# A change to a kernel

A Trainium2 kernel in raw Bass. Each change is traced through the code before it is run; then its result is given, and at the end why.

## The inputs

From the reference program:

~~~python
D_MODEL = 1024
BATCH = 1
SEQ = 1024
DEPTH = 2
DEC_BATCH = 8
DEC_SEQ = 8
PAST_LEN = 512
PAGE_SIZE = 128
N_META = 16
BLOCK = 128
N_EVEN = (DEPTH + 1) // 2
N_ODD = DEPTH // 2
H_A = 8
DH_A = 64
W_A = H_A * DH_A
SB_BIAS_LO = 5.0
SB_BIAS_HI = 9.0
H_B = 8
DH_B = 64
W_B = H_B * DH_B
R_DECAY = 64
R_ICLR = 64
R_GATE = 128
B_COLS = 3 * W_B + R_DECAY + R_ICLR + R_GATE
AB_COLS = 3 * W_A + B_COLS
H_C = 4
DK_C = 128
DV_C = 256
QK_C = H_C * DK_C
V_C = H_C * DV_C
CONV_W = 4
C_COLS = 2 * QK_C + V_C + 2 * H_C + V_C
D_FF = math.ceil(8 * D_MODEL / 3 / 256) * 256
RMS_EPS = 1e-6
GN_EPS = 64e-5
kernel_name = 'sb_rwkv7_mlstm_hybrid_step'
~~~

The reference program's inputs, by name, type and shape:

~~~text
x_prompt: float32 [1, 1024, 1024]
x_sample: float32 [8, 8, 1024]
cache_k: float32 [1, 40, 128, 8, 64]
cache_v: float32 [1, 40, 128, 8, 64]
page_table: int32 [8, 4]
state_wkv: float32 [1, 8, 8, 64, 64]
state_shift: float32 [1, 8, 1792]
state_mlstm_c: float32 [1, 8, 4, 128, 256]
state_mlstm_n: float32 [1, 8, 4, 128]
state_mlstm_m: float32 [1, 8, 4]
state_conv: float32 [1, 8, 3, 1024]
meta_tokens: float32 [16, 1024]
g_mix_pre: float32 [2, 1024]
g_mix_post: float32 [2, 1024]
g_ffn_pre: float32 [2, 1024]
g_ffn_post: float32 [2, 1024]
w_in_ab: float32 [1, 1024, 3328]
w_out_ab: float32 [1, 1024, 1024]
sb_bias: float32 [1, 8]
rwkv_mu: float32 [1, 1792]
rwkv_w0: float32 [1, 512]
rwkv_w_decay_up: float32 [1, 64, 512]
rwkv_a0: float32 [1, 512]
rwkv_w_iclr_up: float32 [1, 64, 512]
rwkv_w_gate_up: float32 [1, 128, 512]
rwkv_k_k: float32 [1, 512]
rwkv_k_a: float32 [1, 512]
rwkv_r_k: float32 [1, 512]
rwkv_ln_w: float32 [1, 512]
rwkv_ln_b: float32 [1, 512]
w_in_c: float32 [1, 1024, 3080]
conv_w: float32 [1, 4, 1024]
conv_b: float32 [1, 1024]
mlstm_b_i: float32 [1, 4]
mlstm_b_f: float32 [1, 4]
mlstm_norm_w: float32 [1, 1024]
w_out_c: float32 [1, 1024, 1024]
w_ffn_gate: float32 [2, 1024, 2816]
w_ffn_up: float32 [2, 1024, 2816]
w_ffn_down: float32 [2, 2816, 1024]
~~~

## The kernel

This version passes the check below. Parts that the changes do not touch are left out, as marked.

~~~python
# ... lines 1 to 4 stand in the diff
ALU = mybir.AluOpType
ACT = mybir.ActivationFunctionType
F32 = mybir.dt.float32
F32R = mybir.dt.float32r
I32 = mybir.dt.int32
ds = bass.ds
P = 128
D_MODEL = 1024
KT = D_MODEL // P
N_META, SEQ = 16, 1024
TP = N_META + SEQ
NSEQ, LSEQ = 8, 8
TS = NSEQ * LSEQ
T = TP + TS
NCH = 3
CW = T // NCH
NH, DH = 8, 64
NPAIR = NH // 2
# ... lines 23 to 34 left out
class Stage:
# ... lines 36 to 59 left out
    def pool_dma_sem(self, name):
        return self.nc.alloc_semaphore(name=f"{self.name}_{name}")
# ... lines 62 to 76 left out
def part_waits(engine, parted):
    engine.sem_inc(parted, 1)
# ... lines 79 to 161 left out
class Operand:
# ... lines 163 to 186 left out
    def parts_on_act(self, act):
        plain = self.gain is None
        if not plain:
            act.wait_ge(self.eps_set, 1)
            for ch in range(NCH):
                act.wait_ge(self.summed, ch + 1)
                act.activation(self.rstd[:, chunk(ch)], self.banks(ch), ACT.Ln, bias=self.eps[:, 0:1],
# ... lines 194 to 233 left out
class Sums:
# ... lines 235 to 247 left out
    def on_act(self, act):
        act.wait_ge(self.eps_set, 1)
        for ch in range(NCH):
            at = self.rstd[:, chunk(ch)]
            if self.by is None:
                act.wait_ge(self.summed, ch + 1)
                act.activation(at, self.banks(ch), ACT.Ln, bias=self.eps[:, 0:1], scale=1.0 / D_MODEL
# ... lines 255 to 257 left out
            else:
                act.wait_ge(self.weighed, 2 * ch + 2)
                t = self.by[:, ch, :]
                act.activation(t, t, ACT.Ln, bias=self.eps[:, 0:1], scale=1.0 / D_MODEL).then_inc(self.log_done, 1)
# ... lines 262 to 275 left out
class Added:
# ... lines 277 to 287 left out
    def on_act(self, act, between):
# ... lines 289 to 291 left out
        def root(ch):
            at = self.rstd[:, chunk(ch)]
            act.wait_ge(self.summed, ch + 1)
            act.activation(at, self.bank, ACT.Ln, bias=self.eps[:, 0:1], scale=1.0 / D_MODEL).then_inc(self.log_done, 1)
# ... lines 296 to 347 left out
def project_added(nc, name, c, x, w, n_tiles, store, edge, width):
    n = n_tiles // 2
    ends = slice(TP - LSEQ, T)
    with Stage(nc, name) as s:
# ... lines 352 to 358 left out
        stored = [s.pool_dma_sem(f"stored{p}") for p in range(2)]
# ... lines 360 to 458 left out
def project_heads(nc, name, c, hi, lo, w, mix, rstd, move=None):
    n = KT // 2
    with Stage(nc, name) as s:
# ... lines 462 to 486 left out
        def _(act):
# ... lines 488 to 493 left out
            def copy_out(u):
# ... lines 495 to 497 left out
                for ch in range(NCH):
                    act.wait_ge(unit_done[p], i * 3 + (ch + 1))
                    act.activation(mix[:, u, chunk(ch)], ps[:, p, ch, 0:CW], ACT.Copy).then_inc(copied[p], 1)
# ... lines 501 to 505 left out
            for k in range(KT):
                act.activation(hi[:, k, :], mix[:, k, :], ACT.Copy).then_inc(x_hi_done, 1)
# ... lines 508 to 516 left out
        def _(dve):
# ... lines 518 to 530 left out
            for k in range(KT):
                dve.wait_ge(x_hi_done, k + 1)
                dve.tensor_tensor(lo[:, k, :], mix[:, k, :], hi[:, k, :].bitcast(F32), ALU.subtract
# ... lines 534 to 881 left out
def project_and_prepare(nc, c, a, o, x, xT, x_dram, qk_out, prep, edge, shift_in, carry, mix):
# ... lines 883 to 912 left out
    with Stage(nc, "ab") as s:
# ... lines 914 to 926 left out
        log_w, iclr, gate, cum = (mix[:, k, :] for k in range(4))
# ... lines 928 to 936 left out
        k_stored, stored = s.pool_dma_sem("k_stored"), s.pool_dma_sem("stored")
# ... lines 938 to 975 left out
        def _(pool):
# ... lines 977 to 983 left out
            def tokens(kv, src, i):
# ... lines 985 to 991 left out
            for i in range(NPAIR):
                pool.wait_ge(act_done, ACTS("gate2", i))
                store(prepared(5, 1, i), mix[:, 2:3, :])
# ... lines 995 to 1001 left out
                tokens("k", k_tok, i)
# ... lines 1003 to 1005 left out
                tokens("v", v_tok, i)
# ... lines 1007 to 1085 left out
        def _(act):
# ... lines 1087 to 1105 left out
            def tokens(i, name, dst):
# ... lines 1107 to 1130 left out
            with act.Fori(0, NPAIR) as i:
# ... lines 1132 to 1134 left out
                for ch in range(NCH):
                    copy_out(nth(i, 0), 0, ch)
                    evict(i, f"decay{ch}", log_w, ACT.Sigmoid, bias=par[:, W0, :])
# ... lines 1138 to 1140 left out
                for ch in range(NCH):
                    copy_out(nth(i, 1), 1, ch)
                    evict(i, f"iclr{ch}", iclr, ACT.Sigmoid, bias=par[:, A0, :])
# ... lines 1144 to 1167 left out
                for ch in range(NCH):
                    copy_out(nth(i, 4), 0, ch)
                    tokens(i, f"kT{ch}", k_tok)
# ... lines 1171 to 1173 left out
                for ch in range(NCH):
                    copy_out(nth(i, 5), 1, ch)
                    tokens(i, f"vT{ch}", v_tok)
        @block.vector
        def _(dve):
# ... lines 1179 to 1215 left out
            with dve.Fori(0, NPAIR) as i:
                g2 = mix[:, ds(i + NPAIR, 1), :]
# ... lines 1218 to 1260 left out
                                              op0=ALU.mult, op1=ALU.mult))
                dve.wait_ge(dve_done, DVE("kk_unit", i))
                step(dve.scalar_tensor_tensor(out=be_ka[:, 0, :], in0=al_ro[:, 0, :], scalar=-1.0, in1=iclr,
                                              op0=ALU.mult, op1=ALU.mult))
                dve.wait_ge(dve_done, DVE("be_base", i))
                step(dve.tensor_tensor(al_ro[:, 0, :], al_ro[:, 0, :], log_w, ALU.mult))
                step(dve.tensor_tensor(be_ka[:, 0, :], be_ka[:, 0, :], cum, ALU.mult))
                mine = carry[:, ds(i, 1), :]
                e_of = small_e[:, :].unsqueeze(1)
                step(dve.tensor_tensor(mine[:, :, 0:7], e_of[:, :, E_AT:E_AT + 7], e_of[:, :, M_AT + 1:M_AT + 8], ALU.mult))
                step(dve.tensor_tensor(mine[:, :, 7:8], e_of[:, :, EM_AT:EM_AT + 1], e_of[:, :, M_AT:M_AT + 1], ALU.mult))
                step(dve.tensor_copy(mine[:, :, 8:17], e_of[:, :, E_AT + 7:E_AT + 16]))
                split(nth(i, 6), 0)
                for ch in range(NCH):
                    dve.wait_ge(pe_done, PE(f"bonus{ch}", i))
                    step(dve.tensor_tensor(g2[:, :, chunk(ch)], extra[:, 1:2, in_bank], raw[:, 2:3, chunk(ch)], ALU.mult))
# ... lines 1277 to 1283 stand in the diff
        q_diag = s.sb("q_diag", [P, NPAIR, NSEQ, 2, LSEQ])
        WIN = 2 * NH * LSEQ
        q_pad, w_pad = s.sb("q_pad", [P, NPAIR, NSEQ * WIN + 16]), s.sb("w_pad", [P, NSEQ, NPAIR * P + 16])
        q_flat = q_pad[:, :, :].rearrange("p k n -> p (k n)")
        w_flat = w_pad[:, :, :].rearrange("p b n -> p (b n)")
        v_sb = s.sb("v_new", [TS, NH * DH])
        bias8, bias_row = s.sb("bias8", [P, NH]), s.sb("bias_row", [P, NSEQ, NH, LSEQ])
        table = s.sb("table", [1, NSEQ * N_PAGES], I32)
        k_page, v_page = s.sb("k_page", [P, 2, NSEQ, NH * DH]), s.sb("v_page", [P, 2, NSEQ, NH * DH])
        kT = s.sb("kT", [P, 2, NPAIR, P])
        z, e = s.sb("z", [P, W]), s.sb("e", [P, W])
        soft, later, w = s.sb("soft", [P, W]), s.sb("later", [P, W]), s.sb("w", [P, W])
        z_ps = s.ctx.enter_context(nc.psum_tensor("atts_z_ps", [P, 2, W], F32))
        sum_ps = s.ctx.enter_context(nc.psum_tensor("atts_sum_ps", [P, W], F32))
        out_ps = s.ctx.enter_context(nc.psum_tensor("atts_out_ps", [P, NPAIR, NSEQ, 2, LSEQ], F32))
        t_ps = s.ctx.enter_context(nc.psum_tensor("atts_t_ps", [P, 2, NPAIR, P], F32))
# ... lines 1300 to 1305 stand in the diff
            s.sem(n) for n in ("z_mm", "z_scaled", "z_capped", "exp_done", "log_done", "sp_max"))
        sums_mm, later_done, w_done, att_done, pv_mm = (s.sem(n) for n in
                                                        ("sums_mm", "later_done", "w_done", "att_done", "pv_mm"))
        sp_masked, att_masked, out_done, parted = (s.sem(n) for n in ("sp_masked", "att_masked", "out_done", "parted"))
        block = s.block()
        seq_mask = c["same_seq_earlier"][:, :].rearrange("k (b t) -> k b t", t=LSEQ)
        @block.sync
        def _(sp):
            sp.dma_start(table[:, :], page_table.rearrange("(o b) n -> o (b n)", o=1)).then_inc(table_in, 16)
            for x, row in ((q, 0), (k_new, NPAIR)):
                sp.dma_start(x[:, :, :], proj[row * P:(row + NPAIR) * P, TP:].rearrange("(k p) t -> p k t", p=P)
                             ).then_inc(inputs, 16)
            sp.dma_start(v_sb[:, :], v_new).then_inc(inputs, 16)
            sp.dma_start(bias8[:, :], bias[0:1, :].to_broadcast([P, NH])).then_inc(inputs, 16)
            sp.wait_ge(table_in, 16)
            def page(j, b):
                return ds(sp.value_load(table[0:1, ds((b + 1) * N_PAGES - 1 - j, 1)], min_val=0,
                                        max_val=cache_k.shape[0] - 1), 1)
            with sp.Fori(0, N_PAGES // 2) as i:
                for slot in range(2):
                    sp.wait_ge(kT_done, i * (2 * NSEQ) + (slot + 1) * NSEQ)
                    part_waits(sp, parted)
                    for b in range(NSEQ):
                        sp.dma_start(k_page[:, slot, b, :],
                                     cache_k[page(i * 2 + slot, b)].rearrange("o t h d -> (o t) (h d)")
                                     ).then_inc(k_in[slot][b], 16)
                    sp.wait_ge(pv_mm, i * 2 + (slot + 1))
                    part_waits(sp, parted)
                    for b in range(NSEQ):
                        sp.dma_start(v_page[:, slot, b, :],
                                     cache_v[page(i * 2 + slot, b)].rearrange("o t h d -> (o t) (h d)")
                                     ).then_inc(v_in[slot][b], 16)
        @block.gpsimd
        def _(pool):
            pool.memset(q_diag[:, :, :, :, :], 0.0).then_inc(q_zero, 1)
# ... lines 1341 to 1346 stand in the diff
                pe.wait_ge(sp_max, n + 1)
                if not later_too:
                    pe.wait_ge(sp_masked, NH)
                if later_too:
                    pe.wait_ge(w_done, n)
                mm = pe.matmul(sum_ps[0:keys, :], c["neg_tri"][0:keys, 0:keys], soft[0:keys, :], start=True,
                               stop=not later_too)
                if later_too:
                    pe.wait_ge(later_done, n)
                    mm = pe.matmul(sum_ps[0:keys, :], c["neg_ones"][:, 0:keys], later[:, :], start=False, stop=True)
                mm.then_inc(sums_mm, 1)
            pe.sem_inc(pv_mm, 1)
            pe.wait_ge(inputs, 64)
            pe.wait_ge(q_set, 2)
            for hp in range(NPAIR):
                mm = pe.matmul(z_ps[0:TS, 1, :].rearrange("k (b c) -> k b c", b=NSEQ)[:, :, hp * 16:hp * 16 + 16],
                               k_new[:, hp, :], q_diag[:, hp, :, :, :].rearrange("p b h t -> p b (h t)"),
# ... lines 1364 to 1409 left out
        def _(dve):
# ... lines 1411 to 1436 left out
            dve.wait_ge(pads_zero, 1)
# ... lines 1438 to 1459 left out
            for hh in range(2):
                rows = slice(64 * hh, 64 * hh + 64)
                dve.tensor_copy(mix[rows, 0:NPAIR, TP:].rearrange("p k (b t) -> p k b t", t=LSEQ),
                                out_ps[rows, :, :, hh, :]).then_inc(out_done, 1)
        @block.scalar
        def _(act):
            load_exp_ln(nc, act)
            act.sem_inc(kT_done, 2 * NSEQ)
            def weights(n, keys):
                act.wait_ge(z_capped, n + 1)
                act.activation(e[0:keys, :], e[0:keys, :], ACT.Exp).then_inc(exp_done, 1)
                act.wait_ge(exp_done, n + 1)
                act.activation(e[0:keys, :], e[0:keys, :], ACT.Ln, bias=1.0).then_inc(log_done, 1)
                act.wait_ge(w_done, n + 1)
                if keys < P:
                    act.activation(w[0:keys, :], w[0:keys, :], ACT.Exp).then_inc(att_done, 1)
                else:
                    act.activation(w_pad[:, :, 0:NPAIR * P].rearrange("k b (p n) -> k b p n", n=P)[:, :, :, 0:16],
                                   w[:, :].rearrange("k (b p n) -> k b p n", b=NSEQ, n=16), ACT.Exp).then_inc(att_done, 1)
            def copies(i):
                for b in range(NSEQ):
                    act.wait_ge(turned, i * NSEQ + (b + 1))
# ... lines 1482 to 1487 stand in the diff
BLOCK = 16
LEVELS = (4, 5, 6)
def level_masks(pool, levels, made):
    for k, l in enumerate(LEVELS):
        size = 2 << l
        half = size // 2
        m = levels[:, k, :].rearrange("t (b s) -> t b s", s=size)
        pool.memset(m, 1.0).then_inc(made, 1)
        pool.wait_ge(made, 4 * k + 1)
        pool.affine_select(out=m, in_=m, compare_op=ALU.is_ge, fill=0.0, base=0,
                           pattern=[[-size, P // size], [0, size]], channel_multiplier=1).then_inc(made, 1)
        pool.wait_ge(made, 4 * k + 2)
        pool.affine_select(out=m, in_=m, compare_op=ALU.is_ge, fill=0.0, base=half - 1,
                           pattern=[[size, P // size], [0, size]], channel_multiplier=-1).then_inc(made, 1)
        pool.wait_ge(made, 4 * k + 3)
        pool.memset(m[:, :, 0:half], 0.0).then_inc(made, 1)
def dense(dram):
    return dram[:, 0:P * P].rearrange("q (t s) -> t q s", s=P)
def diagonal(dram):
# ... lines 1507 to 1513 stand in the diff
    if part == 0:
        engine.memset(blocks[:, 0:BLOCK * BLOCK:BLOCK + 1], 1.0).then_inc(done, 1)
    for k in BLOCK_PARTS[part]:
        rows = BLOCK - 1 - k
        of = scratch[:, 0:rows * k].rearrange("z (i j) -> z i j", j=k)
        engine.wait_ge(done, n + 2 * k - 1)
        engine.tensor_tensor(of, z[:, k + 1:BLOCK, k:k + 1].to_broadcast([BLOCKS, rows, k]),
                             z[:, k:k + 1, 0:k].to_broadcast([BLOCKS, rows, k]), ALU.mult).then_inc(done, 1)
        engine.wait_ge(done, n + 2 * k)
        engine.tensor_tensor(z[:, k + 1:BLOCK, 0:k], z[:, k + 1:BLOCK, 0:k], of, ALU.add).then_inc(done, 1)
    if part == len(BLOCK_PARTS) - 1:
        engine.wait_ge(done, n + BLOCK_OPS - 1)
        engine.tensor_copy(turned.rearrange("z (i j) -> z i j", j=BLOCK), z.rearrange("z i j -> z j i")).then_inc(done, 1)
BLOCKS = 4 * P // BLOCK
def weave(plan, *streams):
    for which in plan:
        next(streams[which])
def attention_and_rwkv(nc, c, a, o, qk_in, v_tokens, bias, prep, carry, mix, strict_d, t_d, u_d):
# ... lines 1532 to 1535 left out
    levels_of = [(), LEVELS, LEVELS, LEVELS, LEVELS] * NPAIR
    problems = [[(N, hh) for N in tiles for hh in range(2)] for tiles in groups]
    group_of = {N: g for g, tiles in enumerate(groups) for N in tiles}
    tile_order = [N for tiles in groups for N in tiles]
    previous = dict(zip(tile_order[1:], tile_order))
    rows_of = [r for _, r in TILES] * NPAIR
    col_of = [slice(at, at + r) for at, r in TILES] * NPAIR
    def halves(g):
        return len(problems[g]) // 2
    def pair_of(N):
        return N // NT
    def is_sample(N):
        return N % NT == SAMPLE
    def alike(g):
        tiles = groups[g]
        if rows_of[tiles[0]] == rows_of[tiles[-1]]:
            return [(0, 2 * len(tiles), tiles[0])]
        return [(2 * k, 2 * k + 2, N) for k, N in enumerate(tiles)]
    def part_of(g, h):
# ... lines 1555 to 1568 stand in the diff
        for k in range(max(len(inverse), len(tiles))):
            for items in inverse[k:k + 1] + tiles[k:k + 1] + blocks[k:k + 1]:
                r_steps += items
    r_steps = [("st_in", 0, 0), ("st_in", 0, 1)] + r_steps
    SPACING = 3
    def spread(at, items):
        for item in items:
            r_steps.insert(at, item)
            at = min(at + SPACING, len(r_steps))
    for i in range(NPAIR):
        r_steps.insert(r_steps.index(("x", NT * i + SAMPLE)) - SPACING, ("seq", NT * i + SAMPLE))
        sample_out = [("states_out", i, k) for k in range(2)] + [("state_saved", i)]
        if i + 1 < NPAIR:
            sample_out += [("st_in", i + 1, k) for k in range(2)]
        spread(r_steps.index(("s", NT * i + SAMPLE)) + SPACING, sample_out)
        post = [("mean", i, ch) for ch in range(NCH)] + [("sq", i)] + [("var", i, ch) for ch in range(NCH)]
        at = r_steps.index(("s", NT * i + LAST)) + 1
        spread(at, post[:1] + [("state_out", i)] + post[1:] + [("rstd", i), ("fin", i)])
    G = 512
    steps = []
    blocks = [(N_META + G, 8), (N_META, 4)]
    for i in range(NPAIR):
        for hh in range(2):
            for q0, top in blocks:
                for kt in range(top, -1, -1):
                    lo = max(0, N_META + P * (kt - 1) - q0) if kt else 0
                    steps.append((i, hh, q0, G, kt, lo, kt > 0 and N_META + P * (kt - 1) >= q0, kt == 0))
            steps.append((i, hh, 0, N_META, 0, 0, True, True))
    NS = len(steps)
    PAIR_STEPS = NS // NPAIR
    HEAD_STEPS = PAIR_STEPS // 2
    first = [n == 0 or steps[n - 1][7] for n in range(NS)]
    diag_at = [sum(st[6] for st in steps[:n]) for n in range(NS)]
# ... lines 1602 to 1612 stand in the diff
    for item in r_steps:
        kind = item[0]
        if kind == "gather":
            g = item[1]
            pe_n += [f"m{g}.{q}" for q in range(len(problems[g]))]
            dve_n += [f"m{g}.{q}" for q in range(len(problems[g]))]
        elif kind == "tokens":
            g = item[1]
            pe_n += [f"tok{N}" for N in groups[g]]
            act_n += [f"tok{N}" for N in groups[g]]
        elif kind == "strict":
            g = item[1]
            pe_n += [f"n0{g}", f"n{g}"]
            dve_n += [f"n{g}.{z}" for z in range(len(alike(g)))]
        elif kind == "p":
            _, g, l = item
            pe_n += [f"p{g}.{l}.{h}" for h in range(halves(g))]
# ... lines 1630 to 1634 left out
        elif kind in ("x", "sa"):
# ... lines 1636 to 1638 left out
            if is_sample(N) and kind == "sa":
# ... lines 1640 to 1649 left out
        elif kind == "st_in":
            pe_n += [f"st_in{item[1]}.{item[2]}"]
            dve_n += [f"st_in{item[1]}.{item[2]}"]
        elif kind == "state_out":
            pe_n += [f"state_out{item[1]}"]
            act_n += [f"state_out{item[1]}.{hh}" for hh in range(2)]
        elif kind == "mean":
            pe_n += [f"mean{item[1]}.{item[2]}"]
# ... lines 1658 to 1660 left out
        elif kind == "var":
            pe_n += [f"var{item[1]}.{item[2]}"]
# ... lines 1663 to 1667 left out
        elif kind == "states_out":
            pe_n += [f"states_out{item[1]}.{item[2]}"]
            dve_n += [f"states_out{item[1]}.{item[2]}.{hh}" for hh in range(2)]
    PE, ACTS, DVE = Steps(*pe_n), Steps(*act_n), Steps(*dve_n)
    def last_of(what, g):
        return f"{what}{g}.{levels_of[g][-1]}.{halves(g) - 1}"
# ... lines 1674 to 1677 left out
    with Stage(nc, "mixers") as s:
# ... lines 1679 to 1687 left out
        nn, p1 = s.sb("nn", [P, 2, 4, P]), s.sb("p1", [P, 4, P])
        blocks, turned = s.sb("blocks", [BLOCKS, BLOCK * BLOCK]), s.sb("turned", [BLOCKS, BLOCK * BLOCK])
        share = s.sb("share", [BLOCKS, BLOCK * BLOCK // 4])
# ... lines 1691 to 1707 left out
        sp_, later, w = s.sb("sp", [P, 2, G]), s.sb("later", [P, 3, G]), s.sb("w", [P, 2, G])
# ... lines 1709 to 1718 left out
        parted, levels_made = s.sem("parted"), s.sem("levels_made")
        empty, strict_out, blocks_in = s.sem("empty"), s.sem("strict_out"), s.sem("blocks_in")
        blocks_done, blocks_out, tu_in = s.sem("blocks_done"), s.sem("blocks_out"), s.sem("tu_in")
        prep_in, gate_loaded, state_in = s.sems("prep_in", 2), s.sem("gate_loaded"), s.sem("state_in")
        state_stored, states_stored = s.pool_dma_sem("state_stored"), s.pool_dma_sem("states_stored")
# ... lines 1724 to 1733 left out
        def _(sp):
            with nc.allow_non_contiguous_dma("a column of gains"):
                sp.dma_start(ln_w[:, :], a["rwkv_ln_w"][0].rearrange("(k p) -> p k", p=P)).then_inc(once_in, 16)
            sp.dma_start(bias8[:, :], bias[0:1, :].to_broadcast([P, NH])).then_inc(bias_in, 16)
# ... lines 1738 to 1751 left out
            def load_prep(i):
                sp.dma_start(be_ka[:, i % 2, :, :], prepared(i, 2, 2)).then_inc(prep_in[i % 2], 16)
                sp.dma_start(al_ro[:, i % 2, :, :], prepared(i, 0, 2)).then_inc(prep_in[i % 2], 16)
                sp.dma_start(v_feat[:, i % 2:i % 2 + 1, :], prepared(i, 4, 1)).then_inc(prep_in[i % 2], 16)
            def load_gate(i):
                sp.dma_start(gate[:, :].unsqueeze(1), prepared(i, 5, 1)).then_inc(gate_loaded, 16)
            def load_states(i):
                for hh in range(2):
                    sp.dma_start(state_sq[pair(hh), :, pair(hh)],
                                 a["state_wkv"][0][:, 2 * i + hh:2 * i + hh + 1].rearrange("b o v k -> v (b o) k")
                                 ).then_inc(state_in, 16)
            def strict_blocks(g):
# ... lines 1764 to 1767 left out
                sp.dma_start(dense(strict_d), nn[:, g % 2, :, :]).then_inc(strict_out, 16)
                if g:
                    sp.wait_ge(blocks_out, 32 * g)
                sp.wait_ge(strict_out, 16 * (g + 1))
                part_waits(sp, parted)
                sp.dma_start(blocks.rearrange("z (i j) -> z i j", j=BLOCK), diagonal(strict_d)).then_inc(blocks_in, 16)
            def inverse_blocks(g):
                if g:
                    sp.wait_ge(tu_in, 32 * g)
                sp.wait_ge(blocks_done, BLOCK_OPS * (g + 1))
                part_waits(sp, parted)
                for dram, of in ((t_d, blocks), (u_d, turned)):
                    sp.dma_start(diagonal(dram), of.rearrange("z (i j) -> z i j", j=BLOCK)).then_inc(blocks_out, 16)
                if g >= 2:
                    sp.wait_ge(pe_done, PE(f"sa{groups[g - 2][-1]}"))
                sp.wait_ge(blocks_out, 32 * (g + 1))
# ... lines 1784 to 1803 stand in the diff
                    if kind == "strict":
                        strict_blocks(item[1])
                    elif kind == "block" and item[2] == last_part:
                        inverse_blocks(item[1])
                    elif kind == "st_in" and item[2] == 1 and item[1] + 1 < NPAIR:
                        sp.wait_ge(pe_done, PE(f"st_in{item[1]}.1"))
                        part_waits(sp, parted)
                        load_states(item[1] + 1)
                    elif kind == "y" and item[1] % NT == LAST and pair_of(item[1]) + 2 < NPAIR:
                        sp.wait_ge(pe_done, PE(f"y{item[1]}"))
                        part_waits(sp, parted)
                        load_prep(pair_of(item[1]) + 2)
                    elif kind == "fin" and item[1] + 1 < NPAIR:
                        sp.wait_ge(dve_done, DVE(f"gated{item[1]}"))
                        part_waits(sp, parted)
                        load_gate(item[1] + 1)
                    yield
            def attention_steps():
                for t, part in s_steps:
# ... lines 1823 to 1837 left out
        def _(pool):
            pool.memset(nn[:, :, :, :], 0.0).then_inc(empty, 1)
            pool.memset(state_sq[:, :, :], 0.0).then_inc(once_zero, 1)
            pool.memset(al_seq_all[:, :], 0.0).then_inc(once_zero, 1)
            for hh in range(2):
                pool.wait_ge(once_zero, 2 + hh)
                pool.memset(k_in[pair(1 - hh), hh, :], 0.0).then_inc(once_zero, 1)
            pool.wait_ge(once_zero, 4)
            for k, m in enumerate(("up_to", "earlier", "up_to")):
                pool.tensor_copy(masks[:, k, :], c[m][:, :]).then_inc(once_zero, 1)
                pool.tensor_copy(s_masks[:, k, :], c["same_seq_" + m][:, :]).then_inc(once_zero, 1)
            level_masks(pool, levels, levels_made)
            def rwkv_steps():
                for item in r_steps:
                    if item[0] == "block":
                        if item[2] == 0:
                            pool.wait_ge(blocks_in, 16 * (item[1] + 1))
                            part_waits(pool, parted)
                        invert_blocks(pool, blocks, turned, share, blocks_done, item[1], item[2])
                    elif item[0] == "mean" and item[2] == 0:
                        i = item[1]
                        pool.wait_ge(act_done, ACTS(f"state_out{i}.1"))
                        part_waits(pool, parted)
                        for hh in range(2):
                            pool.dma_start(o["wkv_prompt"][0, 0, 2 * i + hh], state_o[pair(hh), :]
                                           ).then_inc(state_stored, 16)
                    elif item[0] == "state_saved":
                        i = item[1]
                        pool.wait_ge(dve_done, DVE(f"states_out{i}.1.1"))
                        part_waits(pool, parted)
                        for hh in range(2):
                            pool.dma_start(o["wkv_sample"][0][:, 2 * i + hh].rearrange("b v k -> v b k"),
                                           states_o[pair(hh), :, :]).then_inc(states_stored, 16)
                    yield
            def mask(n, x, ready, masked_x):
                pool.wait_ge(ready, n + 1)
                keys, lo, width, k0 = shape(n)
                pool.tensor_tensor(x[0:keys, lo:lo + keys], x[0:keys, lo:lo + keys], c["earlier"][0:keys, 0:keys],
                                   ALU.mult).then_inc(masked_x, 1)
            def attention_steps():
                for t, part in s_steps:
# ... lines 1879 to 1908 left out
        def _(pe):
# ... lines 1910 to 1920 left out
            def gather(g):
# ... lines 1922 to 1935 left out
            def strict(g):
# ... lines 1937 to 1941 left out
                if g >= 2 and levels_of[g - 2]:
# ... lines 1943 to 1953 left out
            def tokens(g):
                if g and levels_of[g - 1]:
# ... lines 1956 to 1964 left out
            def half_products(g, l):
                slot = g % 2
                for h, N in enumerate(groups[g]):
# ... lines 1968 to 1974 left out
                    for q in (2 * h, 2 * h + 1):
                        mm = pe.matmul(ps[0:L, B_M + h, (q % 2) * P:(q % 2) * P + L], nn[0:L, slot, q, 0:L],
# ... lines 1977 to 2016 left out
            def sa_step(N, g, slot, k, L):
                pe.wait_ge(act_done, ACTS(f"x{N}"))
                if levels_of[g]:
# ... lines 2020 to 2027 left out
            def y_step(N, slot, k, L, cn):
# ... lines 2029 to 2031 left out
                pe.wait_ge(act_done, ACTS(f"sa{N}"))
# ... lines 2033 to 2067 left out
            def rwkv_steps():
                last_use = []
                for item in r_steps:
                    kind = item[0]
                    if kind == "strict":
                        strict(item[1])
                    elif kind == "gather":
                        gather(item[1])
                    elif kind == "tokens":
                        tokens(item[1])
# ... lines 2078 to 2081 left out
                    elif kind in ("x", "sa", "y", "s"):
# ... lines 2083 to 2087 left out
                        elif kind == "sa":
# ... lines 2089 to 2093 left out
                    elif kind == "st_in":
# ... lines 2095 to 2100 left out
                        last_use = [(DVE, f"st_in{i}.{k}")]
                    elif kind == "state_out":
# ... lines 2103 to 2107 left out
                        last_use = [(ACTS, f"state_out{i}.1")]
                    elif kind == "states_out":
# ... lines 2110 to 2116 left out
                        last_use = [(DVE, f"states_out{i}.{k}.1")]
                    elif kind in ("mean", "var"):
                        _, i, ch = item
                        post_bank(last_use)
                        pe.wait_ge(act_done, ACTS(f"y{NT * i + LAST}" if kind == "mean" else f"sq{i}"))
                        part_waits(pe, parted)
                        src = y[:, i % 2, :] if kind == "mean" else tmp
                        pe.matmul(post_ps[:, in_bank], c["pair_ones"][:, :], src[:, chunk(ch)], start=True, stop=True
                                  ).then_inc(pe_done, 1)
                        last_use = [(DVE, f"centre{i}.{ch}") if kind == "mean" else (ACTS, f"ln{i}.{ch}")]
# ... lines 2127 to 2182 left out
            def attention_steps():
                for t, part in s_steps:
# ... lines 2185 to 2195 left out
        def _(act):
# ... lines 2197 to 2201 left out
            def rwkv_steps():
                for item in r_steps:
                    kind = item[0]
                    if kind == "tokens":
# ... lines 2206 to 2219 left out
                    elif kind == "sa":
                        N = item[1]
                        L = rows_of[N]
                        act.wait_ge(pe_done, PE(f"sa{N}"))
# ... lines 2224 to 2233 left out
                    elif kind == "state_out":
                        i = item[1]
                        act.wait_ge(pe_done, PE(f"state_out{i}"))
# ... lines 2237 to 2246 left out
                    elif kind == "var":
                        _, i, ch = item
                        act.wait_ge(pe_done, PE(f"var{i}.{ch}"))
                        step(act.activation(tmp[:, chunk(ch)], post_ps[:, in_bank], ACT.Ln, bias=gn_eps[:, :],
# ... lines 2251 to 2256 left out
            def attention_steps():
                for t, part in s_steps:
                    if part == 0 and t < NS:
# ... lines 2260 to 2264 left out
                        act.activation(zs[0:keys, t % 3, lo:width], att[0:keys, ZL, lo:width], ACT.Identity,
                                       scale=DH ** -0.5, bias=bias8[0:keys, head:head + 1]).then_inc(z_scaled, 1)
                    if part == 1 and t < NS:
# ... lines 2268 to 2272 left out
                        act.activation(x, x, ACT.Ln, bias=1.0).then_inc(log_done, 1)
# ... lines 2274 to 2282 left out
        def _(dve):
            def step(ins):
                ins.then_inc(dve_done, 1)
            def gather(g):
# ... lines 2287 to 2295 left out
            def strict(g):
                if g >= 2:
                    dve.wait_ge(strict_out, 16 * (g - 1))
                    if levels_of[g - 2]:
                        dve.wait_ge(pe_done, PE(last_of("p", g - 2)))
                dve.wait_ge(pe_done, PE(f"n{g}"))
                for q0, q1, N in alike(g):
                    L, q_n = rows_of[N], q1 - q0
                    mask = c["same_seq_later_row"] if is_sample(N) else c["later_row"]
                    step(dve.tensor_tensor(nn[0:L, g % 2, q0:q1, 0:L],
# ... lines 2306 to 2328 left out
            def next_state(N):
# ... lines 2330 to 2335 left out
                    dve.wait_ge(dve_done, DVE(f"s_add{N}"))
                    step(dve.tensor_tensor(states[:, :, :], states[:, :, :],
                                           carry[:, i, 9:17].unsqueeze(2).to_broadcast([P, NSEQ, P]), ALU.mult))
                    return
                scale = carry[:, i, 7:8] if n == 0 else carry[:, i, 8:9] if n == LAST else carry[:, i, n - 1:n]
                if n == 0:
                    if i:
                        dve.wait_ge(pe_done, PE(f"state_out{i - 1}"))
                    moved_in = ps[:, B_X, S_AT:S_AT + P]
                else:
                    step(dve.tensor_tensor(state[:, :], ps[:, B_X, S_AT:S_AT + P], state[:, :], ALU.add))
                    dve.wait_ge(dve_done, DVE(f"s_add{N}"))
                    moved_in = state[:, :]
                step(dve.scalar_tensor_tensor(out=state[:, :], in0=moved_in, scalar=scale, in1=c["pair_ones"][:, :],
                                              op0=ALU.mult, op1=ALU.mult))
            dve.sem_inc(dve_done, 1)
            dve.memset(gn_eps[:, :], GN_EPS).then_inc(once_done, 1)
# ... lines 2353 to 2359 stand in the diff
                    kind = item[0]
                    if kind == "gather":
                        gather(item[1])
                    elif kind == "strict":
                        strict(item[1])
                    elif kind == "p":
                        off_diagonal(item[1], item[2])
                    elif kind == "d":
                        level(item[1], item[2])
                    elif kind == "seq":
                        N = item[1]
                        i, g = pair_of(N), group_of[N]
                        if i:
                            dve.wait_ge(pe_done, PE(f"s{N - NT}"))
                        else:
                            dve.wait_ge(prep_in[0], 48)
                        step(dve.tensor_copy(al_seq_diag, al_ro[:, i % 2, 0, TP:T].rearrange("p (b t) -> p b t", t=LSEQ)))
                        dve.wait_ge(act_done, ACTS(f"tok{N}"))
                        per_seq(v_seq, tok[0:TS, g % 2, groups[g].index(N), 2, :])
                    elif kind == "sa" and is_sample(item[1]):
                        dve.wait_ge(act_done, ACTS(f"sa{item[1]}"))
# ... lines 2381 to 2383 left out
                    elif kind == "st_in":
                        _, i, k = item
                        dve.wait_ge(pe_done, PE(f"st_in{i}.{k}"))
                        if i:
                            dve.wait_ge(pe_done, PE(f"states_out{i - 1}.1"))
                        step(dve.tensor_copy(states[:, 4 * k:4 * k + 4, :],
                                             post_ps[:, :].rearrange("k (b v) -> k b v", v=P)))
                    elif kind == "mean":
                        _, i, ch = item
                        dve.wait_ge(pe_done, PE(f"mean{i}.{ch}"))
                        step(dve.scalar_tensor_tensor(out=y[:, i % 2, chunk(ch)], in0=post_ps[:, in_bank], scalar=-1.0 / DH,
                                                      in1=y[:, i % 2, chunk(ch)], op0=ALU.mult, op1=ALU.add))
                    elif kind == "fin":
# ... lines 2397 to 2399 left out
                        dve.wait_ge(pe_done, PE(f"var{i}.2"))
# ... lines 2401 to 2406 left out
                        step(dve.tensor_tensor(mix[:, i + NPAIR, :], yi, mix[:, i + NPAIR, :], ALU.add))
                    elif kind == "states_out":
                        _, i, k = item
                        dve.wait_ge(pe_done, PE(f"states_out{i}.{k}"))
# ... lines 2411 to 2416 left out
            def attention_steps():
                for t, part in s_steps:
                    if part == 0 and 0 <= t - 5 < NS and steps[t - 5][7]:
# ... lines 2420 to 2422 left out
                        dve.tensor_copy(mix[pair(hh), i, q0:q0 + width], att[pair(hh), O, 0:width]).then_inc(out_done, 1)
# ... lines 2424 to 2450 left out
HC, DK, DV = 4, 128, 256
QK_TILES = 2 * HC * DK // P
V_TILES = HC * DV // P
CONV_W = 4
BIG = 1e30
N_ENDS = len(TILES) - 1 + NSEQ
def project_og_and_gates(nc, c, x, w_og, og_out, w, b_i, b_f, m_in, o, cols, rows, ends, mix, edge, conv_state, conv_in,
# ... lines 2458 to 2469 left out
    with Stage(nc, "og") as s:
# ... lines 2471 to 2475 left out
        x_i, x_f, a_f, e_f, bcum, m_t, w_end = (mix[0:HC, k, :] for k in range(7))
# ... lines 2477 to 2480 left out
        bias = s.sb("bias", [HC, 2])
# ... lines 2482 to 2485 left out
        og_stored = [s.pool_dma_sem(f"stored{p}") for p in range(2)]
# ... lines 2487 to 2498 left out
        def _(sp):
# ... lines 2500 to 2507 left out
            with nc.allow_non_contiguous_dma("a few values for each head"):
                sp.dma_start(bias[:, 0:1], b_i.rearrange("(h o) -> h o", o=1)).then_inc(loaded, 16)
                sp.dma_start(bias[:, 1:2], b_f.rearrange("(h o) -> h o", o=1)).then_inc(loaded, 16)
# ... lines 2511 to 2592 left out
        def _(act):
# ... lines 2594 to 2618 left out
            act.activation(e_f, e_f, ACT.Ln, bias=1.0).then_inc(l_done, 1)
# ... lines 2620 to 2630 left out
        def _(dve):
# ... lines 2632 to 2675 left out
            step("f_bias", dve.tensor_scalar(x_f, x_f, bias[:, 1:2], None, ALU.add))
# ... lines 2677 to 2684 left out
            step("g", dve.scalar_tensor_tensor(out=x_i, in0=x_i, scalar=bias[:, 0:1], in1=bcum, op0=ALU.add,
# ... lines 2686 to 2728 left out
def mlstm(nc, c, qk, vd, og, conv_w, conv_b, conv_in, norm_w, c_in, n_in, cols, rows, ends, n_out, o, mix):
# ... lines 2730 to 2775 left out
    with Stage(nc, "mlstm") as s:
# ... lines 2777 to 2796 left out
        once_in, once, parted = s.sem("once_in"), s.sem("once"), s.sem("parted")
        x_in, v_in, og_in, c_loaded, pad_done = (s.sem(n) for n in ("x_in", "v_in", "og_in", "c_in", "pad"))
        pe_done, act_done, dve_done = s.sem("pe_done"), s.sem("act_done"), s.sem("dve_done")
        stored, saved = s.pool_dma_sem("stored"), s.sem("saved")
# ... lines 2801 to 2950 left out
        def _(act):
# ... lines 2952 to 2963 left out
            with act.Fori(0, HC) as i:
# ... lines 2965 to 2967 left out
                for x in range(2):
                    step(act.activation(cv[:, x, 0:CONV], xp[:, x, 0:CONV], ACT.Identity, scale=par[:, 0, x:x + 1],
                                        bias=par[:, CONV_W, x:x + 1]))
# ... lines 2971 to 2993 left out
                step(act.activation(rstd[:, :].unsqueeze(2), mv[:, :, 1:2], ACT.Ln, bias=eps[:, :]))
# ... lines 2995 to 2997 left out
        def _(dve):
# ... lines 2999 to 3044 left out
            with dve.Fori(0, HC) as i:
# ... lines 3046 to 3094 left out
                for g in range(len(GROUPS)):
                    dve.wait_ge(pe_done, PE(f"turn{g}", i))
                    for x in range(2):
                        for in_bank, tokens in pieces(g):
                            step(dve.scalar_tensor_tensor(
                                out=mix[:, ds(i * 2 + x, 1), tokens], in0=ps[:, 2 * g + x:2 * g + x + 1, in_bank],
                                scalar=par[:, CONV_W + 1, x:x + 1], in1=gate[:, x:x + 1, tokens],
                                op0=ALU.mult, op1=ALU.mult))
def program(nc, a, o):
    dram = lambda name, shape: nc.dram_tensor(name, shape, F32).ap()
    qk_ab, prep = dram("qk_ab", [2 * NPAIR * P, T]), dram("rwkv_prep", [NPAIR * 6 * P, T])
    block_drams = [dram(n, [4, P * P + P]) for n in ("rwkv_strict", "rwkv_t", "rwkv_u")]
    qkv, og = dram("qkv_proj", [(QK_TILES + V_TILES) * P, T]), dram("og_proj", [V_TILES * P, T])
    with ExitStack() as whole:
# ... lines 3109 to 3111 left out
        mix = sb(whole, "mix", [P, KT, T])
# ... lines 3113 to 3115 left out
        x_dram = dram("x_saved", [D_MODEL, T]).rearrange("(k p) t -> p k t", p=P)
        def operand(ctx, name, src, gain):
            hi, lo = sb(ctx, f"{name}_hi", [P, KT, T], F32R), sb(ctx, f"{name}_lo", [P, KT, T], F32R)
            return Operand(src, gain, hi, lo, mix)
        def parts(ctx, name):
            return sb(ctx, f"{name}_hi", [P, KT, T], F32R), sb(ctx, f"{name}_lo", [P, KT, T], F32R)
        def output_and_ffn(layer, w_out, xT, rstd, move=None):
            with ExitStack() as ctx:
                hi, lo = parts(ctx, f"heads{layer}")
                project_heads(nc, f"out{layer}", c, hi, lo, w_out, mix, rstd, move=move)
            with ExitStack() as ctx:
                hi, lo = parts(ctx, f"ffn_in{layer}")
                x = Added(xT, mix, rstd, gain("g_mix_post", layer), gain("g_ffn_pre", layer), hi, lo)
                ffn(nc, f"ffn{layer}", c, x, a["w_ffn_gate"][layer], a["w_ffn_up"][layer],
                    a["w_ffn_down"][layer], mix)
        constants(nc, c)
        with ExitStack() as layer:
            carry = sb(layer, "carry", [P, NPAIR, 17])
            with ExitStack() as ctx:
                shift_in = sb(ctx, "shift_in", [P, B_TILES, NSEQ])
                rows_to_features(nc, "shift_in", c, [(0, a["state_shift"][0])], B_TILES, NSEQ, shift_in)
                xT = sb(ctx, "xT0", [P, KT, T])
                load_tokens(nc, c, a, xT, gains)
                edge = sb(ctx, "shift_edge", [P, B_TILES, NSEQ + 1])
                x = operand(ctx, "pre0", xT, a["g_mix_pre"][0])
                project_and_prepare(nc, c, a, o, x, xT, x_dram, qk_ab, prep, edge, shift_in, carry, mix)
                features_to_rows(nc, "shift", c, edge, B_TILES, NSEQ + 1,
# ... lines 3143 to 3149 stand in the diff
        output_and_ffn(0, a["w_out_ab"][0], xT, rstd, move=(xT[:, :, :], x_dram))
        with ExitStack() as layer:
            edge = sb(layer, "conv_edge", [P, QK_TILES + V_TILES, NSEQ + 1, CONV_W - 1])
            conv_in = sb(layer, "conv_in", [P, QK_TILES, NSEQ * (CONV_W - 1)])
            n_in, n_out = sb(layer, "n_in", [P, 1, NSEQ * HC]), sb(layer, "n_out", [P, 1, (NSEQ + 1) * HC])
            cols, rows = sb(layer, "gate_cols", [P, 3, len(TILES), HC]), sb(layer, "gate_rows", [HC, 2, T])
            ends = sb(layer, "gate_ends", [HC, N_ENDS])
            w = a["w_in_c"][0]
            with ExitStack() as ctx:
                hi, lo = parts(ctx, "pre1")
                x = Added(xT, mix, rstd, gain("g_ffn_post", 0), gain("g_mix_pre", 1), hi, lo)
                gates_at, og_at = (QK_TILES + V_TILES) * P, (QK_TILES + V_TILES) * P + 2 * HC
                project_added(nc, "qk", c, x, w[:, 0:gates_at], QK_TILES + V_TILES, qkv, edge, CONV_W - 1)
                project_og_and_gates(nc, c, x, w[:, og_at:], og, w[:, gates_at:og_at], a["mlstm_b_i"][0], a["mlstm_b_f"][0],
                                     a["state_mlstm_m"][0], o, cols, rows, ends, mix, edge,
                                     a["state_conv"][0].rearrange("b t n -> (b t) n"), conv_in,
                                     a["state_mlstm_n"][0].rearrange("b h k -> (b h) k"), n_in)
            mlstm(nc, c, qkv[0:QK_TILES * P, :], qkv[QK_TILES * P:, :], og, a["conv_w"][0], a["conv_b"][0], conv_in,
                  a["mlstm_norm_w"][0],
                  a["state_mlstm_c"][0], n_in, cols, rows, ends, n_out, o, mix)
# ... lines 3170 to 3172 left out
        store_added(nc, c, xT, mix, rstd, gain("g_ffn_post", 1), o)
# ... lines 3174 to 3183 left out
def kernel(**inputs):
    import numpy as np
    import concourse.bacc as bacc
    from concourse.bass_utils import run_bass_kernel_spmd
# ... lines 3188 to 3199 left out
~~~

## The check

Each version is built for the chip and then run in the instruction-level simulator with its race detector on. The run must end, and the outputs must be finite and agree with the reference within bounds. A version can fail by a data race, a semaphore race, a deadlock, NaN or inf, wrong values, a read of memory that it has not written, or a refusal by the build. The simulator fills memory that was never written with NaN and refuses most reads of bytes that still belong to an earlier tile.

## Change 1, to the kernel above

~~~diff
--- before.py
+++ after.py
@@ -1,4 +1,5 @@
 from contextlib import ExitStack
+from itertools import accumulate
 from math import exp
 import concourse.bass as bass
 from concourse import mybir
@@ -1277,7 +1278,7 @@
                     dve.wait_ge(dve_done, DVE(f"bonus{ch}", i))
                     step(dve.scalar_tensor_tensor(out=g2[:, :, chunk(ch)], in0=g2[:, :, chunk(ch)], scalar=par[:, LN_B, :],
                                                   in1=mix[:, 2:3, chunk(ch)], op0=ALU.add, op1=ALU.mult))
-def attention_sample(nc, c, proj, v_new, cache_k, cache_v, page_table, bias, mix):
+def attention_sample(nc, c, proj, v_new, cache_k, cache_v, page_table, bias, mix, block_drams):
     W = NSEQ * NH * LSEQ
     with Stage(nc, "atts") as s:
         q, k_new = s.sb("q", [P, NPAIR, TS]), s.sb("k_new", [P, NPAIR, TS])
@@ -1300,6 +1301,7 @@
         inputs, q_zero, q_set, bias_set, later_zero = (s.sem(n) for n in
                                                        ("inputs", "q_zero", "q_set", "bias_set", "later_zero"))
         table_in, q_padded, pads_zero = s.sem("table_in"), s.sem("q_padded"), s.sem("pads_zero")
+        matrices_zero = s.pool_dma_sem("matrices_zero")
         k_in, v_in = ([s.sems(f"{x}{slot}_in", NSEQ) for slot in range(2)] for x in "kv")
         turned, kT_done = s.sem("turned"), s.sem("kT_done")
         z_mm, z_scaled, z_capped, exp_done, log_done, sp_max = (
@@ -1341,6 +1343,11 @@
             pool.memset(q_pad[:, :, :], 0.0).then_inc(pads_zero, 1)
             pool.memset(later[:, :], 0.0).then_inc(later_zero, 1)
             pool.memset(w_pad[:, :, :], 0.0).then_inc(pads_zero, 1)
+            pool.wait_ge(pads_zero, 2)
+            part_waits(pool, parted)
+            for dram in block_drams:
+                pool.dma_start(dense(dram), w_pad[:, 0, 0:4 * P].rearrange("t (q s) -> t q s", s=P)
+                               ).then_inc(matrices_zero, 16)
         @block.tensor
         def _(pe):
             def sums(n, keys, later_too):
@@ -1482,6 +1489,8 @@
                     act.activation(kT[:, b % 2, :, :], t_ps[:, b % 2, :, :], ACT.Copy).then_inc(kT_done, 1)
             weights(0, TS)
             act.wait_ge(pads_zero, 2)
+            part_waits(act, parted)
+            act.wait_ge(matrices_zero, 48)
             with act.Fori(0, N_PAGES) as i:
                 copies(i)
                 weights(i + 1, P)
@@ -1507,7 +1516,7 @@
     return (dram.rearrange("q (b r) -> (q b) r", r=BLOCK * P + BLOCK)[:, 0:BLOCK * P]
             .rearrange("z (i c) -> z i c", c=P)[:, :, 0:BLOCK])
 BLOCK_OPS = 2 * (BLOCK - 2) + 2
-BLOCK_PARTS = [range(1, 4), range(4, 7), range(7, 11), range(11, 15)]
+BLOCK_PARTS = [range(k, k + 2) for k in range(1, BLOCK - 1, 2)]
 def invert_blocks(engine, blocks, turned, scratch, done, g, part):
     z = blocks.rearrange("z (i j) -> z i j", j=BLOCK)
     n = BLOCK_OPS * g
@@ -1555,14 +1564,15 @@
         return 0 if len(alike(g)) == 1 else h
     last_part = len(BLOCK_PARTS) - 1
     blocks_of = [[("block", g, part) for part in range(last_part + 1)] for g in range(len(groups))]
-    r_steps = [("strict", 0), ("gather", 0), ("tokens", 0)] + blocks_of[0] + [("strict", 1)] + blocks_of[1]
+    r_steps = [("strict", 0), ("gather", 0), ("tokens", 0)] + blocks_of[0] + [("strict", 1)]
+    r_steps += blocks_of[1][0:1] + [("gather", 1), ("tokens", 1)] + blocks_of[1][1:]
     for g in range(1, len(groups) + 1):
         inverse, blocks = [], []
         if g < len(groups):
             ahead = [("strict", g + 1)] if g + 1 < len(groups) else []
-            inverse = [[("gather", g), ("tokens", g)] + ahead] + [[("p", g, l), ("d", g, l)] for l in levels_of[g]]
+            inverse = [([("gather", g), ("tokens", g)] if g > 1 else []) + ahead] + [[("p", g, l), ("d", g, l)] for l in levels_of[g]]
         if g + 1 < len(groups):
-            blocks = [[], [], []] + [blocks_of[g + 1][0:1], blocks_of[g + 1][1:2], blocks_of[g + 1][2:]]
+            blocks = [[], []] + [blocks_of[g + 1][k:k + 2] for k in range(0, last_part + 1, 2)]
         tiles = []
         for N in groups[g - 1]:
             tiles += [[("x", N)], [("sa", N)], [("y", N), ("s", N)]]
@@ -1602,11 +1612,15 @@
     sum_at = [sum(not st[7] for st in steps[:n]) for n in range(NS)]
     block_at = [sum(st[7] for st in steps[:n]) for n in range(NS)]
     s_steps = [(t, part) for t in range(NS + 6) for part in range(3)]
+    weight = {"gather": 3, "tokens": 2, "strict": 2, "p": 1, "d": 2, "x": 1, "sa": 1, "y": 1, "s": 1, "st_in": 1, "states_out": 1,
+             "state_out": 1, "mean": 1, "var": 1}
+    shares = [{("tokens", 0): 10, ("strict", 1): 8}.get(item[0:2], weight.get(item[0], 0)) for item in r_steps]
+    shares = list(accumulate(shares))
     plan = []
     done = 0
     for k in range(len(r_steps)):
         plan.append(0)
-        upto = len(s_steps) * (k + 1) // len(r_steps)
+        upto = len(s_steps) * shares[k] // shares[-1]
         plan += [1] * (upto - done)
         done = upto
     pe_n, act_n, dve_n = [], [], []
@@ -1784,20 +1798,16 @@
                 part_waits(sp, parted)
                 for x, dram in enumerate((t_d, u_d)):
                     sp.dma_start(tu[:, g % 2, :, x, :], dense(dram)).then_inc(tu_in, 16)
-            load_prep(0)
-            load_states(0)
-            sp.wait_ge(empty, 1)
-            for dram in (strict_d, t_d, u_d):
-                sp.dma_start(dense(dram), nn[:, 0, :, :]).then_inc(empty, 16)
             load_k(0, 0)
             load_q(0)
+            load_prep(0)
             load_v(0, 0)
+            load_states(0)
             load_k(0, 1)
             load_v(0, 1)
             load_prep(1)
             load_q(1)
             load_gate(0)
-            sp.wait_ge(empty, 1 + 48)
             def rwkv_steps():
                 for item in r_steps:
                     kind = item[0]
@@ -2353,7 +2363,7 @@
             dve.wait_ge(once_done, 1)
             dve.wait_ge(once_in, 16)
             dve.wait_ge(once_zero, 10)
-            dve.wait_ge(empty, 49)
+            dve.wait_ge(empty, 1)
             dve.wait_ge(levels_made, 4 * len(LEVELS))
             def rwkv_steps():
                 for item in r_steps:
@@ -3143,7 +3153,7 @@
                                  [(0, o["shift_prompt"][0]), (1, o["shift_sample"][0])])
             v_tokens = o["v_prompt"][0, 0].rearrange("t h d -> t (h d)")
             attention_sample(nc, c, qk_ab, o["v_sample"][0].rearrange("b t h d -> (b t) (h d)"), a["cache_k"][0],
-                             a["cache_v"][0], a["page_table"], a["sb_bias"], mix)
+                             a["cache_v"][0], a["page_table"], a["sb_bias"], mix, block_drams)
             attention_and_rwkv(nc, c, a, o, qk_ab, v_tokens, a["sb_bias"], prep, carry, mix, *block_drams)
         xT = sb(whole, "xT", [P, KT, T])
         rstd = sb(whole, "rstd", [P, T])
~~~

### Trace

1. Hunks, in order.
 - An `accumulate` import.
 - `attention_sample` gains `block_drams`.
 - A semaphore `matrices_zero`.
 - Pool waits `pads_zero` 2 and issues three DMAs from `w_pad` into the three DRAM matrices.
 - ACT waits `matrices_zero` 48 before its loop.
 - `BLOCK_PARTS` becomes pairs.
 - `r_steps` moves `gather 1` and `tokens 1` and spreads the blocks differently.
 - The weave plan becomes weighted.
 - SP loses the zero-fill through `nn` and reorders its first loads.
 - DVE waits `empty` 1 instead of 49.
 - The caller passes `block_drams`.

2. Shapes of the new DMAs. `w_pad` is [P, 8, 4*128+16], so `w_pad[:, 0, 0:4 * P]` takes columns 0..511 of a 528-wide row; rearranged it is [128, 4, 128]. `dense(dram)` takes 0:16384 of [4, 16512] as [128, 4, 128]. The partition comes from dim 0 only, and both sides are F32, so no cast. `dense` is a module-level function defined later in the file but called only when the kernel is built. Legal.

3. Are the source bytes written before the DMA reads them? Both `q_pad` and `w_pad` memsets increment `pads_zero`, both on Pool, so 2 means both have finished. The Trainium skill's GPSIMD page says consecutive Pool instructions are no barrier but a wait on the completion semaphore is; `pool.wait_ge(pads_zero, 2)` is that wait.

4. Can anything overwrite `w_pad` while the DMAs read it? The printed writer is `weights` with `keys == P`, on ACT. `weights(0, TS)` has keys 64 and writes `w`. The first full call is inside the loop, after `act.wait_ge(matrices_zero, 48)`. Three DMAs of 16 give 48, the full total, so an intermediate count cannot pass it. PE reads of `w_pad` only share a read. The semaphore has one producing queue and one wait for the final value. `sem_inc(parted, 1)` between waits only counts up. No cycle: Pool's DMAs need nothing from ACT.

5. Are the zeros in DRAM before the next stage uses them? ACT cannot leave its block without 48. The mixers stage begins after this stage; the Stage class body is left out, but SBUF reuse between stages already needs the same ordering. `strict_d` is in any case written whole by `dense(strict_d)` from `nn`; `t_d` and `u_d` get only 16x16 diagonal blocks, so they need the zeros, and nothing printed uses those arrays between.

6. The removed `empty` waits. The 48 belonged to DMAs reading `nn[:, 0]`; these are gone, so DVE needs only the memset of `nn`, which raises `empty` to 1. SP's later read of `nn` in `strict_blocks` uses DVE's result. Does `load_states` lose an order against `pool.memset(state_sq)`? The old `load_states(0)` came before `sp.wait_ge(empty, 1)`, so that wait never protected it; whatever orders it lies in lines 1738 to 1751 or earlier, left out, and moving the call later weakens nothing. `load_prep(0)` still gives 48 on `prep_in[0]`, all three on one slot, with `load_prep(1)` on the other.

7. `BLOCK_PARTS`: `range(1, 14+1, 2)` starts at 1, 3, ..., 13, seven ranges covering k = 1..14. Counts: memset 1, then 2 for each k, 28, then the transposed copy 1, total 30 = `BLOCK_OPS`. First trip waits n+1; k=7 waits n+13 after 1+12; k=14 waits n+27 after 1+26; the copy waits n+29. Scratch needs at most 7*8 = 56 of 64. `last_part` is 6, used by SP for `inverse_blocks`; Pool's `blocks_in` wait is still at part 0. Consistent.

8. Do all blocks enter `r_steps`? `blocks` is two empties plus `range(0, 7, 2)`, four groups of 2, 2, 2, 1: length 6, the same as the old 3+3. The loop length is `max(len(inverse), len(tiles))`; `tiles` has three entries a tile. Thus any length that held the old six holds the new six. `strict g+1` is at k=0, and `block(g+1, 0)` at k=2, so it still follows. The last part is still at k=5, after the `sa` of the last tile of g-1 at k=4, which `inverse_blocks` waits for.

9. Does moving `gather 1` and `tokens 1` change engine orders? Blocks are used only by Pool and SP. Ignoring inserted items, PE, ACT and DVE see strict 0, gather 0, tokens 0, strict 1, gather 1, tokens 1, strict 2, exactly as before. For g=1 `inverse[0]` is only `ahead`, so nothing is doubled. `tokens(1)` sees `levels_of[0]` empty and skips that wait.

10. The inserted items shift, since positions are counted in items. For `seq`, three before `x` of the sample: it needs tokens of the sample's group, emitted a whole group earlier (group 0 at the head), and for i>0 the earlier pair's `s`. `state_out` sits a few places after `s` of LAST, before the next pair's `s` with `n == 0`, which DVE makes wait for `state_out{i - 1}`. `states_out` precedes `st_in i+1` in the spread. `post_bank(last_use)` follows the actual list order, and `Steps` names are built from it too. No item waits on a later one in the printed lines.

11. The weave. `shares` is cumulative and at the end `shares[k] == shares[-1]`, so `upto` is `len(s_steps)` and every step is taken once. `plan` has one 0 for each item. The keys `item[0:2]` are hashable tuples; `("st_in", 0)` and `("block", g)` fall to defaults, and zero weights merely repeat `upto`. Every engine weaves with the same plan, so the two streams remain in one common order. Shared resources are guarded by counts, not by the distance between streams.

12. The riskiest new access is the DMA read of `w_pad` against ACT's write; `act.wait_ge(matrices_zero, 48)` closes it. The remaining doubt is in left-out lines, such as another wait on `empty` above 1. The forecast is that the version passes.

Verdict before the run: it passes the check (chance of passing: 86 in 100).

### Result

The version deadlocked.

~~~text
DeadlockException: Deadlock detected!
simulate(): machine quiescent with 9 timeline(s) still parked — deadlock:
  Core 0: ACT waits for PE, PE waits for PL, PL waits for ACT.
  The program has branches, so an instruction said to be still to come may never run.
  Core 0: ACT is stuck at I-10660 (EventSemaphore, just before kernel.py:2250): mixers_pe_done (Sem242) is 289 and must be >= 290. PE I-7878 (Matmult, kernel.py:2117) would add 1, but comes 3 instructions after I-7873, where PE is stuck; 267 more instructions would add to it.
  Core 0: PE is stuck at I-7873 (Matmult, kernel.py:2190): mixers_att_masked (Sem222) is 38 and must be >= 39. PL I-4776 (TensorTensor, kernel.py:1885) would add 1, but comes 3 instructions after I-4772, where PL is stuck; 33 more instructions would add to it.
  Core 0: PL is stuck at I-4772 (EventSemaphore, just before kernel.py:1872): mixers_act_done (Sem243) is 90 and must be >= 92. ACT I-10661 (Activation, kernel.py:2250) would add 1, but comes 1 instruction after I-10660, where ACT is stuck; 98 more instructions would add to it.
  Core 0: SP is stuck at I-3356 (EventSemaphore, just before kernel.py:1794): mixers_blocks_done (Sem233) is 355 and must be >= 360. PL I-4778 (TensorTensor, kernel.py:1529) would add 1, but comes 4 instructions after I-4772, where PL is stuck; 244 more instructions would add to it.
  ... the rest is left out
~~~

## Trying a fix

ACT waits for `pe_done` 290, added by PE's `state_out` matmul. PE stands before it, in attention work, at `att_masked` 38 of 39. Pool's `mask` would add that, but Pool waits at its `wkv_prompt` store for `act_done` 92 (now 90), the second `state_out` activation. `post[:1] + [("state_out", i)]` with SPACING 3 puts `("mean", i, 0)` before `("state_out", i)`, so Pool waits for a later item. Such a wait is harmless only while no mask that PE needs falls between the two. The weighted `shares[k]` plan, with the new item order, placed one there. SP's 355 of 360 merely follows Pool. Pool must wait no earlier than the producing item. Keying the store to `state_out` supplies that for every pair and keeps the weighting; `state_saved` already follows `states_out`.

~~~diff
--- before.py
+++ after.py
@@ -1865,5 +1865,5 @@
                             part_waits(pool, parted)
                         invert_blocks(pool, blocks, turned, share, blocks_done, item[1], item[2])
-                    elif item[0] == "mean" and item[2] == 0:
+                    elif item[0] == "state_out":
                         i = item[1]
                         pool.wait_ge(act_done, ACTS(f"state_out{i}.1"))
~~~

At `state_out` Pool has already issued every mask that precedes the item in the common plan, so PE and ACT can reach it and raise `act_done` to 92. The number of stores, their order and both semaphore totals stay, and the store is still issued before the next pair's `state_out`. What remains is a hidden fault: a left-out wait of another engine that also looks ahead in the new plan, later than pair 0. That risk looks moderate to small. Chance of passing: 85 in 100.

The patched version passed the check.

The run confirms that the cycle is gone and that the feared later wait did not show; it was not run on a chip. The patch cures the fault, since Pool's wait now stands at its producer's item. It gives up no part of the change. Keying it to `mean` with `item[2] == 1`, also after `state_out`, would serve too. That PE stood in attention work is read from `att_masked`; its line is left out.

## Why change 1 failed

Deciding rule, from the code: an in-order stream must not wait on a later item when the woven stream between may need that engine. Before the change the same forward wait stood in the kernel. The even split, `len(s_steps) * (k + 1) // len(r_steps)`, with the old block items, let no mask that the cycle needs fall into the gap.

A chip should hang too (not run): the waits are circular, and the Trainium skill's PSUM page makes ScalarE and GpSimd strict FIFO queues and has matmuls start and complete in program order.

The trace in hindsight. Step 10 went wrong: "No item waits on a later one in the printed lines." It checked `seq`, `state_out` and `states_out`, but never Pool's `rwkv_steps`, where the `mean` branch names `state_out{i}.1`.

Step 11 then took one common plan to be enough, with resources "guarded by counts, not by the distance between streams". With a forward wait, distance decides. Step 12 therefore named the wrong riskiest place. The counts in steps 4, 7 and 8 hold. The patched version passed with them unchanged.

To carry over. When a change re-weights or reorders a weave of two instruction streams, list every wait on every engine, Pool and its stores included, whose producer is a later item of the list, and check which steps of the other stream now fall in between.
